# A change to a kernel

A Trainium2 kernel in raw Bass. Each change is traced through the code before it is run; then its result is given, and at the end why.

## The inputs

From the reference program:

~~~python
D_MODEL = 1024
BATCH = 1
SEQ = 128
DEPTH = 1
DEC_BATCH = 1
DEC_SEQ = 512
PAST_LEN = 128
F32 = jnp.float32
GRID_W = 64
EPS = 1e-6
FNET_W = 256
FNET_GROUPS = 4
LRU_W = 256
LRU_BLOCKS = 4
LRU_CONV = 4
LRU_C = 8.0
SC_W = 256
SC_CONV = 3
MLA_HEADS = 8
Q_LORA = 384
KV_LORA = 256
NOPE = 64
ROPE = 32
V_DIM = 64
QK_DIM = NOPE + ROPE
MLA_OUT = MLA_HEADS * V_DIM
N_FREQ = ROPE // 4
ROPE_BASE = 10000.0
ATTN_SCALE = QK_DIM ** -0.5
Q_BLOCK = 128
N_BRANCH = 4
IN_WIDTHS = (FNET_W, LRU_W, LRU_W, SC_W, SC_W, SC_W, Q_LORA, KV_LORA, ROPE)
D_IN = FNET_W + 2 * LRU_W + 3 * SC_W + Q_LORA + KV_LORA + ROPE
N_GROUPS = 4
EXP_PER_GROUP = 8
N_EXPERTS = N_GROUPS * EXP_PER_GROUP
TOP_K = 2
D_EXPERT = 256
kernel_name = 'hybrid_diffusion_prefix_trunk_step'
~~~

The reference program's inputs, by name, type and shape:

~~~text
x_prompt: float32 [1, 128, 1024]
x_sample: float32 [1, 512, 1024]
cache_ckv: float32 [1, 1, 128, 256]
cache_krope: float32 [1, 1, 128, 32]
state_rglru: float32 [1, 1, 2, 256]
c: float32 [1, 1024]
c_ctx: float32 [1024]
norm1_g: float32 [1, 1024]
norm2_g: float32 [1, 1024]
w_ada: float32 [1, 1024, 6144]
b_ada: float32 [1, 6144]
w_in: float32 [1, 1024, 2208]
lru_conv: float32 [1, 4, 256]
lru_wa: float32 [1, 2, 4, 64, 64]
lru_ba: float32 [1, 2, 256]
lru_wx: float32 [1, 2, 4, 64, 64]
lru_bx: float32 [1, 2, 256]
lru_lam: float32 [1, 2, 256]
sc_conv: float32 [1, 3, 256]
g_qa: float32 [1, 384]
w_qb: float32 [1, 384, 8, 96]
g_kva: float32 [1, 256]
w_kvb: float32 [1, 256, 8, 128]
g_qn: float32 [1, 96]
g_kn: float32 [1, 96]
w_pf: float32 [1, 256, 1024]
w_pl: float32 [1, 256, 1024]
w_ps: float32 [1, 256, 1024]
w_pm: float32 [1, 512, 1024]
w_gate: float32 [1, 1024, 4096]
w_out: float32 [1, 1024, 1024]
w_gr: float32 [1, 1024, 4]
b_gr: float32 [1, 4]
w_er: float32 [1, 1024, 32]
b_er: float32 [1, 32]
w1: float32 [1, 32, 1024, 256]
w3: float32 [1, 32, 1024, 256]
w2: float32 [1, 32, 256, 1024]
~~~

## The kernel

This version passes the check below. Parts that the changes do not touch are left out, as marked.

~~~python
from contextlib import ExitStack
import numpy as np
import concourse.bass as bass
from concourse import mybir
P = 128
D = 1024
KD = D // P
NLAT = 512
NCTX = 128
NT = NLAT + NCTX
TT = NT // P
LT = NLAT // P
# ... lines 13 to 15 left out
H = 8
NOPE, ROPE, VD = 64, 32, 64
QK = NOPE + ROPE
# ... lines 19 to 25 left out
ADA = 6 * D // P
ADA_CHUNKS = 12
NG, NE8, NE = 4, 8, 32
FE = 256
C = 80
NX = (2 * NT - 1) // C
CHUNKS = NE + NX
# ... lines 33 to 43 left out
EW = KD * 2 * FE + 2 * D
W13 = KD * 2 * FE
# ... lines 46 to 62 left out
TINY, NTINY = columns([("ss1", TT), ("ss2", TT), ("ssq", 2 * TT), ("sskr", KT), ("rs", 16), ("mhalf", 10),
                       ("sp4", 4), ("nsp4", 4), ("lm", 4), ("lr", 4), ("ls", 4), ("lp", 4), ("lq", 4), ("hb", 8),
                       ("fin", 4), ("gcol", 1), ("mx", 2), ("nmx", 2), ("rsum", 2), ("rinv", 2), ("wt", 2 * TT),
                       ("pause", 4)])
Z_NAMES = ["xl0", "xl1", "c0", "c1", "xs0", "xs1", "gl0", "gl1", "b0", "b1", "uf0", "uf1"]
FRONT = [("ada_a", 1)] + [(f"xt{k}", 1) for k in range(KD)]
# ... lines 69 to 76 stand in the diff
JOB = {n: i for i, (n, _) in enumerate(FRONT)}
def filled_count(name):
    return sum(not n.startswith("ada") for n, _ in FRONT[:JOB[name] + 1])
def drained_count(n):
# ... lines 81 to 91 stand in the diff
    with ctx:
        def sb(name, n, dt=F32):
            return ctx.enter_context(nc.sbuf_tensor(name, [P, n], dt))
        def sem(name):
            return ctx.enter_context(nc.semaphore(name))
        def view(t, at, *shape):
            v = t[:, at:at + int(np.prod(shape))]
            if len(shape) == 1:
                return v
            names = "abcd"[:len(shape)]
# ... lines 102 to 107 stand in the diff
        xg = view(r_w, TT * D, 2, D)
        wide = view(r_w, (TT + 2) * D, D)
        yab = view(r_w, 0, 2, 2, D)
# ... lines 111 to 120 left out
        y_sb = view(r_b, 0, 2, D)
        xgT = view(r_b, 2 * D, 2, KD, C)
# ... lines 123 to 131 left out
        o_tok = view(r_c, 4 * NT, TT, H * VD)
        wexp = [r_a[:, 0:EW], r_c[:, 0:EW]]
        r_t = sb("r_t", 2 * H * QK)
# ... lines 135 to 141 stand in the diff
        qkv_tok = view(r_v, 0, TT, QKV)
        v_sb = view(r_v, 0, KT, H * VD)
        kr_tok = view(sb("r_kr", KT * ROPE), 0, KT, ROPE)
# ... lines 145 to 172 left out
        scond = view(sb("scond", 2 * KD), 0, KD, 2)
        ada = view(sb("ada", ADA * 2), 0, ADA, 2)
        mod1 = view(sb("mod1", KD * 2), 0, KD, 2)
        rowsrc = view(sb("rowsrc", 8 * KD), 0, 8, KD)
        rowsT = sb("rowsT", P)
# ... lines 178 to 183 left out
        chunk_tok = ints[:, tok0:tok0 + CHUNKS]
# ... lines 185 to 200 left out
        def col(name, i=0, n=1):
            return cols[:, COLS[name][0] + i:COLS[name][0] + i + n]
# ... lines 203 to 206 left out
        def tiny(name, i=0, n=None):
            lo, hi = TINY[name]
            return tinys[:, lo + i:(lo + i + n) if n else hi]
        def spread(ap, axis, n):
            v = ap.unsqueeze(axis)
            shape = list(v.shape)
            shape[axis] = n
            return v.broadcast_to(shape)
        ident, tri = const("ident"), const("tri")
# ... lines 216 to 225 left out
        ada_used = sem("ada_used")
        filled = sem("front_filled")
# ... lines 228 to 236 left out
        s_mod1 = sem("mod1_ready")
# ... lines 238 to 252 left out
        s_kss = sem("head_squares")
        s_krs = sem("head_sums")
# ... lines 255 to 260 stand in the diff
        s_nmx = sem("max_ready")
        s_prob = sem("probs_ready")
        s_T = sem("probT_filled")
        s_pT = sem("probT_ready")
        s_V = sem("pv_filled")
        s_o = sem("o_ready")
# ... lines 267 to 294 left out
        w13_loaded = [sem(f"w13_loaded{i}") for i in range(2)]
        w2_loaded = [sem(f"w2_loaded{i}") for i in range(2)]
        xg_loaded = [sem(f"xg_loaded{i}") for i in range(2)]
        s_xT = sem("xgT_filled")
        s_xTd = sem("xgT_ready")
        s_A = sem("hidden_filled")
        s_eth = sem("expert_tanh")
        s_e1 = sem("expert_gated")
        s_hT = sem("hidden_ready")
        s_Y = sem("y_filled")
        s_ya = sem("y_half_act")
        s_yd = sem("y_half_dve")
        y_stored = [sem(f"y_stored{i}") for i in range(2)]
# ... lines 308 to 311 left out
        x_T, x_Td, x_A, x_th, x_g, x_h = (sem("x_filledT"), sem("x_readyT"), sem("x_hidden"), sem("x_tanh"),
# ... lines 313 to 317 left out
            def step(ins):
                n[0] += 1
                ins.then_inc(s, 1)
                eng.wait_ge(s, n[0])
            return step
        def take(eng, name):
            eng.wait_ge(filled, filled_count(name))
            return psum[:, JOB[name] % 4, :]
        def drain(name):
            return drained[JOB[name] % 4]
        def wait_drained(eng, *names):
            for name in names:
                eng.wait_ge(drain(name), drained_count(JOB[name]))
        def ring_wait(eng, name):
            n = USE[name]
            eng.wait_ge(ring_loaded[n % 2], 16 * (n // 2 + 1))
            return wring[n % 2]
        block = ctx.enter_context(nc.Block())
        @block.sync
        def _(sp):
            def load(name, dst, src):
                sp.dma_start(dst, src).then_inc(loaded[name], 16)
            def ring_free(name):
# ... lines 341 to 344 left out
                if before.startswith("ada"):
                    sp.wait_ge(ada_used, int(before[3:]) + 1)
                else:
                    last = {"win0": "c1", "win1": "gl1", "win2": "uf1", "dft": "fy1", "qkvA": "qkv4",
                            "qkvB": "qkv4", "wkv": "vk5", "wq": "q4"}[before]
                    sp.wait_ge(filled, filled_count(last))
            def ring(name, src):
                ring_free(name)
                n = USE[name]
                sp.dma_start(wring[n % 2][:, 0:src.shape[1]], src).then_inc(ring_loaded[n % 2], 16)
            x_dram = a["x"].rearrange("(t p) d -> p t d", p=P)
            for s in (y_stored[0], y_stored[1], x_st):
                sp.sem_inc(s, 16)
# ... lines 358 to 368 left out
            ring("ada2", a["w_ada"][2])
            ring("ada3", a["w_ada"][3])
            for i in range(3):
                ring(f"win{i}", a["w_in"][i])
# ... lines 373 to 382 stand in the diff
                sp.dma_start(wb[:, s], a["w_br"][bass.ds(m + s, 1), :, :]
                             .rearrange("a p (k n) -> (a p) k n", k=10)).then_inc(wb_loaded[s], 16)
            sp.wait_ge(s_yl, 2)
            for s in range(2):
                ring_free(f"gate{s}")
# ... lines 388 to 390 left out
            wait_drained(sp, "ct4")
            sp.dma_start(out["krope"], kr_tok[:, LT, :]).then_inc(s_out, 16)
            sp.dma_start(out["ckv"].rearrange("p (k t) -> p k t", k=2), ckvT[:, :, NLAT:NT]).then_inc(s_out, 16)
            sp.wait_ge(s_rowsT, 1)
            sp.dma_start(rows_d.rearrange("i (k p) -> (i k) p", p=P), rowsT[0:8 * KD, :]).then_inc(s_rowsd, 16)
            sp.wait_ge(s_oTd, 4)
            for s in range(2):
                sp.dma_start(wexp[s][:, 0:W13], a["w_e"][s, :, 0:W13]).then_inc(w13_loaded[s], 16)
                sp.dma_start(wexp[s][:, W13:EW], a["w_e"][s, :, W13:EW]).then_inc(w2_loaded[s], 16)
# ... lines 400 to 416 left out
            sp.dma_start(chunk_tok[0:C, 0:2], table_d.rearrange("(c p) a -> p (c a)", p=C)[:, 0:2],
                         allow_slow_non_contiguous=True) \
                .then_inc(s_tab[0], 16)
            sp.dma_start(chunk_tok[0:C, 2:CHUNKS], table_d.rearrange("(c p) a -> p (c a)", p=C)[:, 2:CHUNKS],
                         allow_slow_non_contiguous=True) \
                .then_inc(s_tab[1], 16)
            def store_y(c, s):
                sp.wait_ge(s_ya, c + (s + 3))
# ... lines 425 to 438 stand in the diff
            n_x = sp.value_load(xinfo[0:1, NX:NX + 1], min_val=0, max_val=NX)
            with sp.Fori(0, NX) as x:
                with sp.If(x < n_x):
                    sp.wait_ge(x_st, (x + 1) * 16)
                    sp.wait_ge(s_yzero, 16)
                    e = sp.value_load(xinfo[0:1, bass.ds(x, 1)], min_val=0, max_val=NE - 1)
                    sp.dma_start(wexp[0], a["w_e"][bass.ds(e, 1), :, :].rearrange("a p n -> (a p) n")) \
                        .then_inc(x_w, 16)
                    sp.dma_start(xtok_id[0:C, :], table_d.rearrange("(c p) a -> c p a", p=C)
                                 [bass.ds(x + NE, 1), :, :].rearrange("a p b -> (a p) b")).then_inc(x_idx, 16)
                    sp.wait_ge(x_yd, x + 1)
                    sp.dma_start(y_d.rearrange("(c p) d -> c p d", p=C)[bass.ds(x + NE, 1), :, :]
                                 .rearrange("a p d -> (a p) d"), y_sb[0:C, 0, :]).then_inc(x_st, 16)
# ... lines 452 to 456 left out
        def _(pe):
            mm, flip = nc.tensor.matmul, nc.tensor.transpose
            def begin(name):
                n = JOB[name]
                if n >= 4:
                    pe.wait_ge(drained[n % 4], drained_count(n - 4))
                return psum[:, n % 4, :]
# ... lines 464 to 481 stand in the diff
                o = begin(f"xt{k}")
                for t in range(TT):
                    ins = flip(o[:, t * P:(t + 1) * P], xtok[:, t, k * P:(k + 1) * P], ident)
                ins.then_inc(filled, 1)
            def wide_z(name):
                i = Z_NAMES.index(name)
                w = ring_wait(pe, f"win{i // 4}").rearrange("p (j k n) -> p j k n", j=4, k=KD)
                o = begin(name)
                for k in range(KD):
                    ins = both(o, w[:, i % 4, k, :], h1T[:, k, :], start=(k == 0), stop=(k == KD - 1))
                ins.then_inc(filled, 1)
            def lru_gates(d, j):
                for x in range(2):
# ... lines 495 to 497 left out
                    both(o, lruw[:, (d * 2 + x) * 2 + j, :], xc[:, j, :], start=True, stop=True).then_inc(filled, 1)
# ... lines 499 to 510 left out
            for t in range(TT):
# ... lines 512 to 515 left out
                ins.then_inc(filled, 1)
            wait_drained(pe, *[f"fa{t}" for t in range(TT)])
            w = ring_wait(pe, "dft").rearrange("p (t s n) -> p t s n", t=LT, s=2)
            wc = const("dftc").rearrange("p (s n) -> p s n", s=2)
            for j in range(2):
# ... lines 521 to 528 left out
                ins.then_inc(filled, 1)
            def qkv(t):
                o = begin(f"qkv{t}")
                for k in range(KD):
                    w = ring_wait(pe, "qkvA" if k < 4 else "qkvB")[:, (k % 4) * QKV:(k % 4 + 1) * QKV]
# ... lines 534 to 536 left out
                ins.then_inc(filled, 1)
            def latents_T(t):
                o = begin(f"ct{t}")
                pe.wait_ge(s_qn, t + 1)
                for i in range(CT):
                    ins = flip(o[:, i * P:(i + 1) * P], qkv_tok[:, t, i * P:(i + 1) * P], ident)
                ins.then_inc(filled, 1)
            qkv(0)
            for t in range(1, TT):
# ... lines 546 to 556 stand in the diff
                    wait_drained(pe, *[f"ct{u}" for u in range(TT)])
                    pe.wait_ge(loaded["ckv"], 16)
                w = ring_wait(pe, "wkv")[:, 0:2 * D].rearrange("p (k n) -> p k n", k=2)
                for k in range(2):
                    for n in range(2):
                        ins = mm(o[:, n * 512:(n + 1) * 512], ckvT[:, k, t * P:(t + 1) * P],
                                 w[:, k, n * 512:(n + 1) * 512], start=(k == 0), stop=(k == 1))
                ins.then_inc(filled, 1)
            def queries(t):
                o = begin(f"q{t}")
                w = ring_wait(pe, "wq")[:, 0:3 * H * QK].rearrange("p (k n) -> p k n", k=3)
# ... lines 568 to 571 left out
                ins.then_inc(filled, 1)
            def heads_T(name, n):
# ... lines 574 to 577 left out
                ins.then_inc(filled, 1)
# ... lines 579 to 603 left out
            for i, (h, t) in enumerate(UNITS):
                keys = [0, 1, 2, 3, 5] if t < LT else [4]
                pe.wait_ge(s_prob, i + 1)
                if i >= 1:
                    pe.wait_ge(s_pT, i)
                for j in range(len(keys)):
                    ins = flip(psum[:, 2, j * P:(j + 1) * P], prob[:, i % 2, j * P:(j + 1) * P], ident)
# ... lines 611 to 616 stand in the diff
                for j, kt in enumerate(keys):
                    ins = mm(psum[:, 3, (i % 2) * 512:(i % 2) * 512 + VD], probT[:, i % 2, j * P:(j + 1) * P],
                             v_sb[:, kt, h * VD:(h + 1) * VD], start=(j == 0), stop=(j == len(keys) - 1))
                ins.then_inc(s_V, 1)
            pe.wait_ge(s_o, len(UNITS))
            for p in range(4):
                for t in range(TT):
                    ins = flip(psum[:, p, t * P:(t + 1) * P], o_tok[:, t, p * P:(p + 1) * P], ident)
# ... lines 625 to 644 left out
            wo = [ring_wait(pe, "woutA"), ring_wait(pe, "woutB")]
# ... lines 646 to 672 left out
            for t in range(TT + 1):
                for u in range(min(t + 1, TT)):
                    ins = mm(psum[:, 1, t * NE:(t + 1) * NE], tri if u == t else ones[:, :], msum[:, u, :],
                             start=(u == 0), stop=(u == min(t, TT - 1)))
            ins.then_inc(s_pre, 1)
            def hidden(w, s):
# ... lines 679 to 685 stand in the diff
                w2 = w[:, W13:EW].rearrange("p (k n) -> p k n", k=2)
                for k in range(2):
                    for n in range(2):
                        ins = mm(y[0:C, n * 512:(n + 1) * 512], hT[:, s, k, :], w2[:, k, n * 512:(n + 1) * 512],
                                 start=(k == 0), stop=(k == 1))
                return ins
            def chunk_T(s):
# ... lines 693 to 716 stand in the diff
                    pe.wait_ge(x_in, (x + 1) * 16)
                    chunk_T(0).then_inc(x_T, 1)
                    pe.wait_ge(x_Td, x + 1)
                    pe.wait_ge(x_w, (x + 1) * 16)
                    hidden(wexp[0], 0).then_inc(x_A, 1)
                    pe.wait_ge(x_h, x + 1)
                    project(wexp[0], 0, psum[:, 2, :]).then_inc(x_Y, 1)
        @block.scalar
        def _(act):
            step = stepper(act, act_step)
            A = nc.scalar.activation
            act.wait_ge(loaded["cond"], 16)
            A(scond, cond, ACT.Tanh, scale=0.5).then_inc(s_aact, 1)
            act.wait_ge(s_lam, 1)
            A(tiny("lr"), tiny("lm"), ACT.Exp, scale=-1.0).then_inc(s_aact, 1)
            act.wait_ge(loaded["x"], 16)
            for t in range(TT):
                if t:
                    act.wait_ge(s_sq1, t)
                A(sqx, xtok[:, t, :], ACT.Square, scale=D ** -0.5, accum_out=tiny("ss1", t, 1)).then_inc(s_sq1, 1)
            act.wait_ge(s_mod1, 1)
            for k in range(0, KD, 2):
                o = take(act, f"xt{k}")
                A(h1T[:, k, 0:NLAT], o[:, 0:NLAT], ACT.Identity, bias=ada[:, k, 0:1], scale=mod1[:, k, 0:1])
                A(h1T[:, k, NLAT:NT], o[:, NLAT:NT], ACT.Identity, bias=ada[:, k, 1:2],
                  scale=mod1[:, k, 1:2]).then_inc(drain(f"xt{k}"), 1)
            def copy_z(n):
                o = take(act, n)
                kind, j = n[:-1], int(n[-1])
                if kind == "xl":
                    A(xl_pad[:, j, XLAT:XLAT + NLAT], o[:, 0:NLAT], ACT.Copy)
                    A(xl_pad[:, j, XCTX:XCTX + NCTX], o[:, NLAT:NT], ACT.Copy).then_inc(drain(n), 1)
# ... lines 749 to 751 left out
                A({"gl": gl, "c": c_sb, "b": b_sb, "uf": uf}[kind][:, j, :], o[:, 0:NT], ACT.Copy) \
                    .then_inc(drain(n), 1)
            def lru_act(n):
# ... lines 755 to 758 left out
                A(lt[:, 0, :], o[:, 0:NT], ACT.Tanh, bias=tiny("hb", n, 1), scale=0.5) \
                    .then_inc(drain(f"l{d}{j}r"), 1)
                o = take(act, f"l{d}{j}i")
                A(lt[:, 1, :], o[:, 0:NT], ACT.Tanh, bias=tiny("hb", 4 + n, 1), scale=0.5) \
                    .then_inc(drain(f"l{d}{j}i"), 1)
# ... lines 764 to 766 left out
                A(lt[:, 3, :], lt[:, 2, :], ACT.Square).then_inc(s_lact, 1)
            def lru_root(n):
                act.wait_ge(s_ldve, 3 * n + 1)
                A(lt[:, 3, :], lt[:, 3, :], ACT.Sqrt, scale=0.25).then_inc(s_lact, 1)
# ... lines 771 to 777 left out
            for j in range(2):
                act.wait_ge(s_gpoly, j + 1)
                A(yf[:, j, :], yf[:, j, :], ACT.Tanh, scale=GELU_C).then_inc(s_gtanh, 1)
# ... lines 781 to 796 left out
            def keys_act(t):
# ... lines 798 to 800 left out
                A(sqbuf[:, 0:H * NOPE], o[:, 0:H * NOPE], ACT.Square).then_inc(s_kss, 1)
                A(v_sb[:, t, :], o[:, 512:1024], ACT.Copy).then_inc(drain(f"vk{t}"), 1)
            def keys_T(t):
                o = take(act, f"kt{t}")
                A(kT[0:QK, :, t * P:(t + 1) * P], o[0:QK, :].rearrange("p (h n) -> p h n", h=H), ACT.Copy) \
                    .then_inc(drain(f"kt{t}"), 1)
            def queries_act(t):
                o = take(act, f"q{t}")
                act.wait_ge(s_krs, KT + t)
                A(sqbuf[:, :], o[:, 0:H * QK], ACT.Square).then_inc(s_kss, 1)
            wait_drained(act, "ct4")
# ... lines 812 to 829 left out
            for i in range(len(UNITS)):
                if i % 2:
# ... lines 832 to 835 left out
                    A(probT[:, 1, 0:w], psum[:, 2, 0:w], ACT.Copy).then_inc(s_pT, 1)
                if i + 2 < len(UNITS):
                    exps(i + 2)
            for p in (0, 2):
                act.wait_ge(s_oT, p + 1)
                A(oT[:, p, :], psum[:, p, 0:NT], ACT.Copy).then_inc(s_oTd, 1)
            act.sem_inc(s_gth, 2)
            with act.Fori(0, KD - 1, 2) as m:
                for g in range(8):
                    act.wait_ge(s_G, m * 4 + (g + 1))
                    act.wait_ge(s_mrg, m * 4 + (g + 1))
                    A(gth[:, g % 2, :], psum[:, (2 * g) % 4, 0:NT], ACT.Tanh, scale=0.5).then_inc(s_gth, 1)
# ... lines 848 to 853 left out
            for t in range(TT):
                act.wait_ge(s_ht, t + 1)
                A(h2T[:, :, t * P:(t + 1) * P], psum[:, 2 + t % 2, :].rearrange("p (k n) -> p k n", k=KD), ACT.Copy) \
                    .then_inc(s_htd, 1)
            act.wait_ge(s_rexp, 1)
            A(r("e4"), r("e4"), ACT.Exp).then_inc(s_ract, 1)
            act.wait_ge(s_rexp, 2)
            A(r("ed"), r("ed"), ACT.Exp).then_inc(s_ract, 1)
            act.wait_ge(s_slot, 2)
            act.sem_inc(s_ya, 2)
# ... lines 864 to 883 stand in the diff
            with act.Fori(0, NX) as x:
                with act.If(x < n_x):
# ... lines 886 to 892 stand in the diff
        def _(dve):
            v = nc.vector
# ... lines 895 to 902 left out
            v.tensor_scalar(scond, scond, 0.5, None, ALU.mult).then_inc(s_scond, 1)
# ... lines 904 to 925 left out
            v.tensor_scalar(tiny("hb"), col("ba", 0, 8), 0.5, None, ALU.mult).then_inc(s_sp, 1)
            dve.wait_ge(s_set, 4)
            v.tensor_tensor(tiny("gcol")[0:NOPE, :], col("gq")[0:NOPE, :], col("gk")[0:NOPE, :], ALU.mult)
# ... lines 929 to 941 stand in the diff
            for k in range(1, KD, 2):
                o = take(dve, f"xt{k}")
                v.tensor_scalar(h1T[:, k, 0:NLAT], o[:, 0:NLAT], mod1[:, k, 0:1], ada[:, k, 0:1], ALU.mult, ALU.add)
                v.tensor_scalar(h1T[:, k, NLAT:NT], o[:, NLAT:NT], mod1[:, k, 1:2], ada[:, k, 1:2],
                                ALU.mult, ALU.add).then_inc(drain(f"xt{k}"), 1)
            def conv(src, width, taps, w, dst, lat, cx, done):
# ... lines 948 to 956 left out
                v.scalar_tensor_tensor(out=dst[:, NLAT:NT], in0=src[:, at + k:at + k + NCTX], scalar=w(k),
                                       in1=convt[:, at:at + NCTX], op0=ALU.mult, op1=ALU.add).then_inc(done, 1)
# ... lines 959 to 962 left out
            for j in range(2):
# ... lines 964 to 966 left out
                v.tensor_tensor(cs_pad[:, j, SCTX:SCTX + NCTX], o[:, NLAT:NT], c_sb[:, j, NLAT:NT], ALU.mult) \
                    .then_inc(drain(f"xs{j}"), 1)
# ... lines 969 to 976 left out
            def lru_dve(n):
# ... lines 978 to 986 left out
                if d == 0:
# ... lines 988 to 993 left out
                    dve.sem_inc(s_ldve, 1)
                else:
# ... lines 996 to 1004 left out
                    dve.sem_inc(s_ldve, 1)
# ... lines 1006 to 1017 left out
            for t in range(TT):
                o = take(dve, f"fa{t}")
                v.tensor_copy(af[:, t, :], o[:, 0:512]).then_inc(drain(f"fa{t}"), 1)
            for j in range(2):
                o = take(dve, f"fy{j}")
                v.tensor_copy(yf[:, j, :], o[:, 0:NT]).then_inc(drain(f"fy{j}"), 1)
            def latents(t):
                o = take(dve, f"qkv{t}")
                dve.wait_ge(s_ssq, t + 1)
                v.tensor_copy(qkv_tok[:, t, :], o[:, 0:QKV]).then_inc(drain(f"qkv{t}"), 1)
# ... lines 1028 to 1033 left out
            def take_latents(t):
                o = take(dve, f"ct{t}")[:, 0:CT * P].rearrange("p (i n) -> p i n", i=CT)
                v.tensor_tensor(qcT[:, :, t * P:(t + 1) * P], o[:, 0:3, :], spread(col("g_qa", 0, 3), 2, P), ALU.mult)
                v.tensor_tensor(ckvT[:, :, t * P:(t + 1) * P], o[:, 3:CT, :], spread(col("g_kva", 0, 2), 2, P),
                                ALU.mult).then_inc(drain(f"ct{t}"), 1)
# ... lines 1039 to 1042 left out
            take_latents(TT - 1)
            dve.wait_ge(s_ksq, 1)
            step(v.tensor_reduce(tiny("sskr"), rot.rearrange("p a n -> p (a n)")[:, 0:KT * ROPE]
# ... lines 1046 to 1063 stand in the diff
                    dve.wait_ge(filled, filled_count(f"kt{t - 2}"))
                dve.wait_ge(s_kss, t + 1)
                v.tensor_copy(tokbuf[:, b, :, 0:NOPE], o[:, 0:512].rearrange("p (h n) -> p h n", h=H)) \
                    .then_inc(drain(f"vk{t}"), 1)
# ... lines 1068 to 1077 left out
            def queries_dve(t):
                n = KT + t
                o, b = take(dve, f"q{t}"), n % 2
                dve.wait_ge(filled, filled_count(f"kt{n - 2}" if n - 2 < KT else f"qt{n - 2 - KT}"))
                dve.wait_ge(s_kss, n + 1)
                v.tensor_copy(tokbuf[:, b, :, :], o[:, 0:H * QK].rearrange("p (h n) -> p h n", h=H)) \
                    .then_inc(drain(f"q{t}"), 1)
# ... lines 1085 to 1090 left out
            def take_queries(t):
                o = take(dve, f"qt{t}")
                v.tensor_scalar(qT[0:QK, :, t * P:(t + 1) * P], o[0:QK, :].rearrange("p (h n) -> p h n", h=H),
                                tiny("gcol")[0:QK, :], None, ALU.mult).then_inc(drain(f"qt{t}"), 1)
# ... lines 1095 to 1109 left out
            for i, (h, t) in enumerate(UNITS):
                if i % 2 == 0:
# ... lines 1112 to 1115 left out
                    v.tensor_copy(probT[:, 0, 0:w], psum[:, 2, 0:w]).then_inc(s_pT, 1)
                if i + 2 < len(UNITS):
                    maxima(i + 2)
                dve.wait_ge(s_prob, i + 1)
                step(v.reciprocal(tiny("rinv", i % 2, 1), tiny("rsum", i % 2, 1)))
# ... lines 1121 to 1126 stand in the diff
            dve.sem_inc(s_mrg, 2)
            with dve.Fori(0, KD - 1, 2) as m:
                for g in range(8):
                    s, b = divmod(g, 4)
                    dve.wait_ge(s_gth, m * 4 + (g + 3))
                    dve.wait_ge(s_R, m * 4 + (g + 1))
                    v.scalar_tensor_tensor(out=acc if b == 0 else gtmp, in0=gth[:, g % 2, :], scalar=1.0,
                                           in1=psum[:, (2 * g + 1) % 4, 0:NT], op0=ALU.add, op1=ALU.mult) \
# ... lines 1135 to 1176 left out
                step(v.tensor_reduce(r("mm"), eq, AX.X, ALU.max))
                step(v.tensor_tensor(hot, eq, spread(r("mm"), 2, n), ALU.is_equal))
            step(v.tensor_reduce(r("gmax"), lg[:, :, 0:NG], AX.X, ALU.max))
            v.tensor_tensor(r3("e4", NG), lg[:, :, 0:NG], spread(r("gmax"), 2, NG), ALU.subtract).then_inc(s_rexp, 1)
# ... lines 1181 to 1184 left out
            for g in range(NG):
                v.tensor_tensor(r3("mul", NE)[:, :, g * NE8:(g + 1) * NE8], lg[:, :, NG + g * NE8:NG + (g + 1) * NE8],
                                spread(r3("og", NG)[:, :, g], 2, NE8), ALU.mult).then_inc(s_part, 1)
# ... lines 1188 to 1233 left out
            step(v.tensor_tensor(r3("cmp", NE), spread(r("incl"), 1, NX),
                                 spread(const("xio"), 2, NE), ALU.is_le))
            step(v.tensor_reduce(r("xe"), r3("cmp", NE), AX.X, ALU.add))
            step(v.tensor_scalar(r("xe"), r("xe"), float(NE - 1), None, ALU.min))
            step(v.tensor_copy(xinfo[:, 0:NX], r("xe")))
# ... lines 1239 to 1256 stand in the diff
                    gate(x_th, x + 1, x_g, x + 1, 0, x_h)
            dve.wait_ge(loaded["g2r"], 16)
# ... lines 1259 to 1267 left out
        def _(pool):
            g = nc.gpsimd
            step = stepper(pool, pool_step)
            def rstd(x, n, done, add_eps=True):
                if add_eps:
                    step(g.tensor_scalar(x, x, EPS, None, ALU.add))
                g.tensor_tensor(x, x, tiny("mhalf", 0, n), ALU.pow).then_inc(done, 1)
# ... lines 1275 to 1283 left out
            pool.wait_ge(s_mod1, 1)
# ... lines 1285 to 1340 left out
            def gather(dst, idx, done):
                pool.indirect_dma_start(dst, None, h2_d, bass.IndirectOffsetOnAxis(ap=idx, axis=0)).then_inc(done, 16)
# ... lines 1343 to 1351 left out
            with pool.Fori(2, NE - 1, 2) as c:
                for s in range(2):
                    pool.wait_ge(s_xT, c + (s - 1))
# ... lines 1355 to 1363 stand in the diff
                    pool.wait_ge(x_idx, (x + 1) * 16)
                    pause(2)
                    gather(xg[0:C, 0, :], xtok_id[0:C, :], x_in)
            for s in range(2):
                pool.wait_ge(y_stored[s], 8 * NE + 16)
# ... lines 1369 to 1404 left out
def kernel(x_prompt, x_sample, cache_ckv, cache_krope, state_rglru, c, c_ctx,
# ... lines 1406 to 1432 left out
    gate = f(w_gate)[0].reshape(KD, P, 4, KD, P)
# ... lines 1434 to 1449 left out
        "w_kv": _tiles(cat([wkvb[:, :, :NOPE].reshape(KVL, -1), wkvb[:, :, NOPE:].reshape(KVL, -1)], axis=1), None),
        "w_q": _tiles(f(w_qb)[0].reshape(QL, -1), None),
# ... lines 1452 to 1458 left out
    ins, given = {}, {}
# ... lines 1460 to 1462 left out
        ins[name] = nc.dram_tensor(f"in_{name}", list(v.shape), F32, kind="ExternalInput").ap()
# ... lines 1464 to 1470 left out
~~~

## The check

Each version is built for the chip and then run in the instruction-level simulator with its race detector on. The run must end, and the outputs must be finite and agree with the reference within bounds. A version can fail by a data race, a semaphore race, a deadlock, NaN or inf, wrong values, a read of memory that it has not written, or a refusal by the build. The simulator fills memory that was never written with NaN and refuses most reads of bytes that still belong to an earlier tile.

## Change 1, to the kernel above

~~~diff
--- before.py
+++ after.py
@@ -69,8 +69,7 @@
 FRONT += [(n, 1) for n in ("xl0", "xl1", "c0", "c1", "xs0", "xs1", "gl0", "gl1", "l00r", "l00i", "b0", "l01r", "l01i",
                            "b1", "l10r", "l10i", "uf0", "l11r", "l11i", "uf1",
                            "fa0", "fa1", "fa2", "fa3", "fa4", "fy0", "fy1",
-                           "qkv0", "qkv1", "ct0", "qkv2", "ct1", "qkv3", "ct2", "qkv4", "ct3", "ct4",
-                           "ada_b", "rt")]
+                           "qkv0", "qkv1", "ct0", "qkv2", "ct1", "qkv3", "ct2", "qkv4", "ct3", "ct4")]
 FRONT += [("vk0", 2), ("vk1", 2), ("kt0", 1), ("vk2", 2), ("kt1", 1), ("vk3", 2), ("kt2", 1), ("vk4", 2), ("kt3", 1),
           ("vk5", 2), ("kt4", 1), ("q0", 1), ("kt5", 1), ("q1", 1), ("qt0", 1), ("q2", 1), ("qt1", 1), ("q3", 1),
           ("qt2", 1), ("q4", 1), ("qt3", 1), ("qt4", 1)]
@@ -81,11 +80,12 @@
     return sum(d for i, (_, d) in enumerate(FRONT[:n + 1]) if i % 4 == n % 4)
 LAST_IN_SLOT = [drained_count(max(i for i in range(len(FRONT)) if i % 4 == s)) for s in range(4)]
 RING_USES = [f"ada{i}" for i in range(4)] + ["win0", "win1", "win2", "dft", "qkvA", "qkvB"]
-RING_USES += [f"ada{i}" for i in range(4, ADA_CHUNKS)] + ["wkv", "wq"]
+RING_USES += ["wkv", "wq"] + [f"ada{i}" for i in range(4, ADA_CHUNKS)]
 RING_USES += [f"gate{i}" for i in range(KD)] + ["woutA", "woutB"]
 USE = {n: i for i, n in enumerate(RING_USES)}
 GATE0 = USE["gate0"]
 UNITS = [(h, t) for h in range(H) for t in range(TT)]
+ROWS_UNIT = 36
 BRANCH = [(0, 2), (2, 4), (4, 6), (6, 10)]
 def build(nc, a, out):
     ctx = ExitStack()
@@ -102,6 +102,8 @@
             return v.rearrange(f"p ({' '.join(names)}) -> p {' '.join(names)}",
                                **{x: s for x, s in zip(names[1:], shape[1:])})
         psum = ctx.enter_context(nc.psum_tensor("psum", [P, 4, 1024], F32))
+        ada_o = psum[:, 3, 960:1024]
+        rows_o = psum[0:8 * KD, 3, 640:640 + P]
         r_w = sb("r_w", 2 * RING)
         wring = [r_w[:, 0:RING], r_w[:, RING:2 * RING]]
         h2 = view(r_w, 0, TT, D)
@@ -135,7 +137,7 @@
         uf = view(r_t, 0, 2, NT)
         tokbuf = view(r_t, 0, 2, H, QK)
         hT = view(r_t, 0, 2, 2, C)
-        gate_e = view(r_t, 4 * C, 2, C)
+        gate_e = view(r_t, 4 * C, 2, 2, C)
         sqbuf = sb("sqbuf", H * QK)
         r_v = sb("r_v", 5 * QKV)
         sqx = view(r_v, 0, D)
@@ -255,6 +257,7 @@
         s_hr = sem("head_rstd")
         s_qsc = sem("q_scaled")
         s_tok = sem("tokbuf_ready")
+        s_rt = sem("rowsT_filled")
         s_rowsT = sem("rowsT_ready")
         s_rowsd = sem("rows_stored")
         s_S = sem("scores_filled")
@@ -373,10 +376,10 @@
             ring("dft", a["dft"])
             ring("qkvA", a["w_qkv"][0])
             ring("qkvB", a["w_qkv"][1])
+            ring("wkv", a["w_kv"])
+            ring("wq", a["w_q"])
             for i in range(4, ADA_CHUNKS):
                 ring(f"ada{i}", a["w_ada"][i])
-            ring("wkv", a["w_kv"])
-            ring("wq", a["w_q"])
             def gate_weights(m, s):
                 sp.dma_start(wring[(GATE0 + s) % 2], a["w_gate"][bass.ds(m + s, 1), :, :]
                              .rearrange("a p n -> (a p) n")).then_inc(ring_loaded[(GATE0 + s) % 2], 16)
@@ -425,14 +428,26 @@
                 sp.wait_ge(s_yd, c + (s + 3))
                 sp.dma_start(y_d.rearrange("(c p) d -> c p d", p=C)[bass.ds(c + s, 1), :, :]
                              .rearrange("a p d -> (a p) d"), y_sb[0:C, s, :]).then_inc(y_stored[s], 16)
-            with sp.Fori(0, NE - 3, 2) as c:
+            def expert_part(e, s, lo, hi, done):
+                sp.dma_start(wexp[s][:, lo:hi], a["w_e"][bass.ds(e, 1), :, lo:hi].rearrange("a p n -> (a p) n")) \
+                    .then_inc(done[s], 16)
+            def next_w13(c, s):
+                sp.wait_ge(s_A, c + (s + 2))
+                expert_part(c + (s + 3), 1 - s, 0, W13, w13_loaded)
+            def next_w2(c, s):
+                sp.wait_ge(s_Y, c + (s + 1))
+                expert_part(c + (s + 2), s, W13, EW, w2_loaded)
+            next_w13(-1, 0)
+            with sp.Fori(0, NE - 5, 2) as c:
                 for s in range(2):
-                    w_next = a["w_e"][bass.ds(c + (s + 2), 1), :, :].rearrange("a p n -> (a p) n")
-                    sp.wait_ge(s_A, c + (s + 1))
-                    sp.dma_start(wexp[s][:, 0:W13], w_next[:, 0:W13]).then_inc(w13_loaded[s], 16)
-                    sp.wait_ge(s_Y, c + (s + 1))
-                    sp.dma_start(wexp[s][:, W13:EW], w_next[:, W13:EW]).then_inc(w2_loaded[s], 16)
+                    next_w2(c, s)
                     store_y(c, s)
+                    next_w13(c, s)
+            next_w2(NE - 4, 0)
+            store_y(NE - 4, 0)
+            next_w13(NE - 4, 0)
+            next_w2(NE - 4, 1)
+            store_y(NE - 4, 1)
             for s in range(2):
                 store_y(NE - 2, s)
             sp.wait_ge(s_slot, 2)
@@ -464,18 +479,17 @@
             def both(o, w, x, **flags):
                 mm(o[:, 0:NLAT], w, x[:, 0:NLAT], **flags)
                 return mm(o[:, NLAT:NT], w, x[:, NLAT:NT], **flags)
-            def modulation(o, first, last):
-                for ch in range(first, last):
-                    w = ring_wait(pe, f"ada{ch}").rearrange("p (k n) -> p k n", k=KD)
-                    for j in range(4):
-                        m = (ch - first) * 4 + j
-                        for k in range(KD):
-                            ins = mm(o[:, 2 * m:2 * m + 2], w[:, k, j * P:(j + 1) * P], scond[:, k, :],
-                                     start=(k == 0), stop=(k == KD - 1))
+            def modulation(o, m):
+                ch, j = divmod(m, 4)
+                w = ring_wait(pe, f"ada{ch}").rearrange("p (k n) -> p k n", k=KD)
+                for k in range(KD):
+                    ins = mm(o, w[:, k, j * P:(j + 1) * P], scond[:, k, :], start=(k == 0), stop=(k == KD - 1))
+                if j == 3:
                     ins.then_inc(ada_used, 1)
             o = begin("ada_a")
             pe.wait_ge(s_scond, 1)
-            modulation(o, 0, 4)
+            for m in range(16):
+                modulation(o[:, 2 * m:2 * m + 2], m)
             pe.wait_ge(loaded["consts"], 16)
             pe.wait_ge(s_xhat, TT)
             for k in range(KD):
@@ -546,11 +560,6 @@
                 qkv(t)
                 latents_T(t - 1)
             latents_T(TT - 1)
-            o = begin("ada_b")
-            modulation(o, 4, ADA_CHUNKS)
-            o = begin("rt")
-            pe.wait_ge(s_mod1, 2)
-            flip(o[0:8 * KD, 0:P], rowsrc.rearrange("p i k -> p (i k)"), ident).then_inc(filled, 1)
             def keys_values(t):
                 o = begin(f"vk{t}")
                 if t == 0:
@@ -611,6 +620,11 @@
                 ins.then_inc(s_T, 1)
                 if i + 2 < len(UNITS):
                     scores(i + 2)
+                if i < ADA - 16:
+                    modulation(ada_o[:, 2 * i:2 * i + 2], 16 + i)
+                if i == ROWS_UNIT:
+                    pe.wait_ge(s_mod1, 2)
+                    flip(rows_o, rowsrc.rearrange("p i k -> p (i k)"), ident).then_inc(s_rt, 1)
                 pe.wait_ge(s_pT, i + 1)
                 if i >= 2:
                     pe.wait_ge(s_o, i - 1)
@@ -679,7 +693,7 @@
                 wv = w[:, 0:W13].rearrange("p (k n) -> p k n", k=KD)
                 for f in range(4):
                     for k in range(KD):
-                        ins = mm(psum[:, 1, f * C:(f + 1) * C], wv[:, k, f * P:(f + 1) * P], xgT[:, s, k, :],
+                        ins = mm(psum[:, 1, s * 512 + f * C:s * 512 + (f + 1) * C], wv[:, k, f * P:(f + 1) * P], xgT[:, s, k, :],
                                  start=(k == 0), stop=(k == KD - 1))
                 return ins
             def project(w, s, y):
@@ -693,24 +707,36 @@
                 for k in range(KD):
                     ins = flip(psum[:, 0, k * P:k * P + C], xg[0:C, s, k * P:(k + 1) * P], ident[0:C, 0:C])
                 return ins
+            def first_product(c, s):
+                pe.wait_ge(w13_loaded[1 - s], c * 8 + 16 * (s + 1))
+                pe.wait_ge(s_xTd, c + (s + 2))
+                hidden(wexp[1 - s], 1 - s).then_inc(s_A, 1)
+            def last_product(c, s):
+                pe.wait_ge(w2_loaded[s], c * 8 + 16)
+                pe.wait_ge(s_hT, c + (s + 1))
+                pe.wait_ge(s_ya, c + (s + 1))
+                pe.wait_ge(s_yd, c + (s + 1))
+                project(wexp[s], s, psum[:, 2 + s, :]).then_inc(s_Y, 1)
             pe.wait_ge(s_slot, 2)
             pe.wait_ge(xg_loaded[0], 16)
             chunk_T(0).then_inc(s_xT, 1)
-            with pe.Fori(0, NE - 1, 2) as c:
+            pe.wait_ge(w13_loaded[0], 16)
+            pe.wait_ge(s_xTd, 1)
+            hidden(wexp[0], 0).then_inc(s_A, 1)
+            pe.wait_ge(xg_loaded[1], 16)
+            chunk_T(1).then_inc(s_xT, 1)
+            with pe.Fori(0, NE - 3, 2) as c:
                 for s in range(2):
-                    pe.wait_ge(w13_loaded[s], c * 8 + 16)
-                    pe.wait_ge(s_xTd, c + (s + 1))
-                    hidden(wexp[s], s).then_inc(s_A, 1)
-                    pe.wait_ge(xg_loaded[1 - s], c * 8 + 16 * (s + 1))
-                    chunk_T(1 - s).then_inc(s_xT, 1)
-                    pe.wait_ge(w2_loaded[s], c * 8 + 16)
-                    pe.wait_ge(s_hT, c + (s + 1))
-                    pe.wait_ge(s_ya, c + (s + 1))
-                    pe.wait_ge(s_yd, c + (s + 1))
-                    project(wexp[s], s, psum[:, 2 + s, :]).then_inc(s_Y, 1)
+                    first_product(c, s)
+                    pe.wait_ge(xg_loaded[s], c * 8 + 32)
+                    chunk_T(s).then_inc(s_xT, 1)
+                    last_product(c, s)
+            first_product(NE - 2, 0)
+            last_product(NE - 2, 0)
+            last_product(NE - 2, 1)
             pe.wait_ge(s_ya, NE + 2)
             pe.wait_ge(s_yd, NE + 2)
-            pe.wait_ge(s_xTd, NE + 1)
+            pe.wait_ge(s_xTd, NE)
             n_x = pe.value_load(xinfo[0:1, NX:NX + 1], min_val=0, max_val=NX)
             with pe.Fori(0, NX) as x:
                 with pe.If(x < n_x):
@@ -864,20 +890,30 @@
             def take_T(s, done):
                 A(xgT[:, s, :, :], psum[:, 0, :].rearrange("p (k n) -> p k n", k=KD)[:, :, 0:C], ACT.Copy) \
                     .then_inc(done, 1)
-            def tanh_a(done):
-                A(gate_e, psum[:, 1, 0:2 * C].rearrange("p (f n) -> p f n", f=2), ACT.Tanh, scale=0.5) \
-                    .then_inc(done, 1)
+            def tanh_a(s, done):
+                A(gate_e[:, s], psum[:, 1, s * 512:s * 512 + 2 * C].rearrange("p (f n) -> p f n", f=2), ACT.Tanh,
+                  scale=0.5).then_inc(done, 1)
+            def take_y_left(c, s):
+                act.wait_ge(s_Y, c + (s + 1))
+                act.wait_ge(y_stored[s], c * 8 + 16)
+                A(y_sb[0:C, s, 0:512], psum[0:C, 2 + s, 0:512], ACT.Copy).then_inc(s_ya, 1)
             act.wait_ge(s_xT, 1)
             take_T(0, s_xTd)
-            with act.Fori(0, NE - 1, 2) as c:
+            act.wait_ge(s_A, 1)
+            tanh_a(0, s_eth)
+            act.wait_ge(s_xT, 2)
+            take_T(1, s_xTd)
+            with act.Fori(0, NE - 3, 2) as c:
                 for s in range(2):
-                    act.wait_ge(s_A, c + (s + 1))
-                    tanh_a(s_eth)
-                    act.wait_ge(s_xT, c + (s + 2))
-                    take_T(1 - s, s_xTd)
-                    act.wait_ge(s_Y, c + (s + 1))
-                    act.wait_ge(y_stored[s], c * 8 + 16)
-                    A(y_sb[0:C, s, 0:512], psum[0:C, 2 + s, 0:512], ACT.Copy).then_inc(s_ya, 1)
+                    act.wait_ge(s_A, c + (s + 2))
+                    tanh_a(1 - s, s_eth)
+                    act.wait_ge(s_xT, c + (s + 3))
+                    take_T(s, s_xTd)
+                    take_y_left(c, s)
+            act.wait_ge(s_A, NE)
+            tanh_a(1, s_eth)
+            for s in range(2):
+                take_y_left(NE - 2, s)
             for s in range(2):
                 act.wait_ge(y_stored[s], 8 * NE + 16)
             n_x = act.value_load(xinfo[0:1, NX:NX + 1], min_val=0, max_val=NX)
@@ -886,7 +922,7 @@
                     act.wait_ge(x_T, x + 1)
                     take_T(0, x_Td)
                     act.wait_ge(x_A, x + 1)
-                    tanh_a(x_th)
+                    tanh_a(0, x_th)
                     act.wait_ge(x_Y, x + 1)
                     A(y_sb[0:C, 0, :], psum[0:C, 2, :], ACT.Copy).then_inc(x_yd, 1)
         @block.vector
@@ -929,13 +965,12 @@
             dve.wait_ge(s_rstd1, 1)
             for t in range(TT):
                 v.tensor_scalar(xtok[:, t, :], xtok[:, t, :], tiny("ss1", t, 1), None, ALU.mult).then_inc(s_xhat, 1)
-            def take_modulation(name, first, n, used):
+            def take_modulation(o, first, n, used):
                 dve.wait_ge(ada_used, used)
-                o = psum[:, JOB[name] % 4, 0:2 * n].rearrange("p (m c) -> p m c", c=2)
-                v.tensor_tensor(ada[:, first:first + n, :], o, spread(col("b_ada", first, n), 2, 2), ALU.add) \
-                    .then_inc(drain(name), 1)
-                wait_drained(dve, name)
-            take_modulation("ada_a", 0, 16, 4)
+                return v.tensor_tensor(ada[:, first:first + n, :], o.rearrange("p (m c) -> p m c", c=2),
+                                       spread(col("b_ada", first, n), 2, 2), ALU.add)
+            take_modulation(psum[:, JOB["ada_a"] % 4, 0:32], 0, 16, 4).then_inc(drain("ada_a"), 1)
+            wait_drained(dve, "ada_a")
             v.scalar_tensor_tensor(out=mod1, in0=ada[:, 8:16, :], scalar=1.0, in1=spread(col("g1", 0, KD), 2, 2),
                                    op0=ALU.add, op1=ALU.mult).then_inc(s_mod1, 1)
             dve.wait_ge(s_mod1, 1)
@@ -1046,18 +1081,15 @@
                                  .rearrange("p (t n) -> p t n", n=ROPE), AX.X, ALU.add))
             v.tensor_scalar(tiny("sskr"), tiny("sskr"), 1.0 / QK, EPS, ALU.mult, ALU.add).then_inc(s_ksq, 1)
             dve.wait_ge(s_ksq, 2)
-            take_modulation("ada_b", 16, 32, ADA_CHUNKS)
-            for i in range(2):
-                for w, at_ in ((0, 16), (6, 40)):
-                    v.tensor_scalar(rowsrc[:, w + i, :], ada[:, at_:at_ + KD, i], 0.5, None, ALU.mult)
-                v.scalar_tensor_tensor(out=rowsrc[:, 2 + i, :], in0=ada[:, 32:40, i], scalar=1.0,
-                                       in1=col("g2", 0, KD), op0=ALU.add, op1=ALU.mult)
-                ins = v.tensor_copy(rowsrc[:, 4 + i, :], ada[:, 24:32, i])
-            ins.then_inc(s_mod1, 1)
-            o = take(dve, "rt")
-            v.tensor_copy(rowsT[0:8 * KD, :], o[0:8 * KD, 0:P]).then_inc(drain("rt"), 1)
-            wait_drained(dve, "rt")
-            dve.sem_inc(s_rowsT, 1)
+            def residual_rows():
+                step(take_modulation(ada_o, 16, 32, ADA_CHUNKS))
+                for i in range(2):
+                    for w, at_ in ((0, 16), (6, 40)):
+                        v.tensor_scalar(rowsrc[:, w + i, :], ada[:, at_:at_ + KD, i], 0.5, None, ALU.mult)
+                    v.scalar_tensor_tensor(out=rowsrc[:, 2 + i, :], in0=ada[:, 32:40, i], scalar=1.0,
+                                           in1=col("g2", 0, KD), op0=ALU.add, op1=ALU.mult)
+                    ins = v.tensor_copy(rowsrc[:, 4 + i, :], ada[:, 24:32, i])
+                ins.then_inc(s_mod1, 1)
             def keys_dve(t):
                 o, b = take(dve, f"vk{t}"), t % 2
                 if t >= 2:
@@ -1121,6 +1153,11 @@
                 dve.wait_ge(s_V, i + 1)
                 v.tensor_scalar(o_tok[:, t, h * VD:(h + 1) * VD], psum[:, 3, (i % 2) * 512:(i % 2) * 512 + VD],
                                 tiny("rinv", i % 2, 1), None, ALU.mult).then_inc(s_o, 1)
+                if i == ROWS_UNIT - 4:
+                    residual_rows()
+                if i == ROWS_UNIT:
+                    dve.wait_ge(s_rt, 1)
+                    v.tensor_copy(rowsT[0:8 * KD, :], rows_o).then_inc(s_rowsT, 1)
             for p in (1, 3):
                 dve.wait_ge(s_oT, p + 1)
                 v.tensor_copy(oT[:, p, :], psum[:, p, 0:NT]).then_inc(s_oTd, 1)
@@ -1239,18 +1276,25 @@
             v.tensor_copy(xinfo[:, NX:NX + 1], r("incl")[:, NE - 1:NE]).then_inc(s_slot, 1)
             def gate(tanh, n_t, gated, n_g, hs, done):
                 dve.wait_ge(tanh, n_t)
-                a_, u_ = (psum[:, 1, i * 2 * C:(i + 1) * 2 * C].rearrange("p (f n) -> p f n", f=2) for i in range(2))
-                v.scalar_tensor_tensor(out=gate_e, in0=gate_e, scalar=1.0, in1=a_, op0=ALU.add, op1=ALU.mult) \
+                a_, u_ = (psum[:, 1, hs * 512 + i * 2 * C:hs * 512 + (i + 1) * 2 * C]
+                          .rearrange("p (f n) -> p f n", f=2) for i in range(2))
+                v.scalar_tensor_tensor(out=gate_e[:, hs], in0=gate_e[:, hs], scalar=1.0, in1=a_, op0=ALU.add, op1=ALU.mult) \
                     .then_inc(gated, 1)
                 dve.wait_ge(gated, n_g)
-                v.tensor_tensor(hT[:, hs, :, :], gate_e, u_, ALU.mult).then_inc(done, 1)
+                v.tensor_tensor(hT[:, hs, :, :], gate_e[:, hs], u_, ALU.mult).then_inc(done, 1)
             dve.sem_inc(s_yd, 2)
-            with dve.Fori(0, NE - 1, 2) as c:
+            def take_y_right(c, s):
+                dve.wait_ge(s_Y, c + (s + 1))
+                dve.wait_ge(y_stored[s], c * 8 + 16)
+                v.tensor_copy(y_sb[0:C, s, 512:1024], psum[0:C, 2 + s, 512:1024]).then_inc(s_yd, 1)
+            gate(s_eth, 1, s_e1, 1, 0, s_hT)
+            with dve.Fori(0, NE - 3, 2) as c:
                 for s in range(2):
-                    gate(s_eth, c + (s + 1), s_e1, c + (s + 1), s, s_hT)
-                    dve.wait_ge(s_Y, c + (s + 1))
-                    dve.wait_ge(y_stored[s], c * 8 + 16)
-                    v.tensor_copy(y_sb[0:C, s, 512:1024], psum[0:C, 2 + s, 512:1024]).then_inc(s_yd, 1)
+                    gate(s_eth, c + (s + 2), s_e1, c + (s + 2), 1 - s, s_hT)
+                    take_y_right(c, s)
+            gate(s_eth, NE, s_e1, NE, 1, s_hT)
+            for s in range(2):
+                take_y_right(NE - 2, s)
             n_x = dve.value_load(xinfo[0:1, NX:NX + 1], min_val=0, max_val=NX)
             with dve.Fori(0, NX) as x:
                 with dve.If(x < n_x):
@@ -1355,9 +1399,7 @@
                     step_in_loop(g.tensor_copy(now_tok[s][0:C, :], chunk_tok[0:C, bass.ds(c + s, 1)]), c + (s - 1),
                                  s)
                     gather(xg[0:C, s, :], now_tok[s][0:C, :], xg_loaded[s])
-            pool.wait_ge(s_xT, NE - 1)
-            gather(xg[0:C, 0, :], chunk_tok[0:C, NE:NE + 1], xg_loaded[0])
-            pool.wait_ge(s_xT, NE + 1)
+            pool.wait_ge(s_xT, NE)
             n_x = pool.value_load(xinfo[0:1, NX:NX + 1], min_val=0, max_val=NX)
             with pool.Fori(0, NX) as x:
                 with pool.If(x < n_x):
~~~

### Trace

1. The hunks in order.
 - FRONT drops `ada_b` and `rt`; later jobs move two PSUM slots.
 - RING_USES puts `wkv`, `wq` before ada4..11; `ROWS_UNIT = 36` is new.
 - `ada_o = psum[:, 3, 960:1024]` and `rows_o = psum[0:64, 3, 640:768]` are new views.
 - `gate_e` gains an s axis; semaphore `s_rt` is new.
 - SP reorders the ring loads and splits expert loads into `next_w13` and `next_w2`.
 - PE: `modulation` handles one m per call; the front's `ada_b` and `rt` calls leave; attention gains modulation and the rows flip; `hidden` writes by `s * 512`; the expert loop is skewed.
 - ACT: `tanh_a` takes s; the loop is skewed and its tail peeled.
 - DVE: `take_modulation`, `residual_rows`, the rows copy, `gate` by hs, and a skewed loop.
 - Pool: the extra gather into xg slot 0 goes, and the last wait becomes `s_xT >= NE`.

2. Does the ring still turn? Positions are wkv 10, wq 11, ada4 12 and so on, with two slots. The `last` map gives qkvA and qkvB `qkv4`, wkv `vk5`, wq `q4`. ada4 follows wkv by two and waits for vk5; ada5 waits for q4; ada6 waits `ada_used >= 5`. PE raises ada_used at j == 3, so m = 19 (unit 3) frees ada4. m = 47 comes at unit 31. DVE waits for 12 after unit 32's output, so this wait is reachable.

3. Is slot 3 free at the first modulation? FRONT now has 68 jobs: 9 + 20 + 7 + 10 + 22. qt4 is 67, slot 3. PE has passed `pe.wait_ge(s_prob, i + 1)` at unit 0. Those probabilities need maxima on DVE and exps on ACT, queued after the front drains. The opening waits at 579-603 are left out, but this chain already covers the printed drains.

4. PSUM banks in attention. Each index of psum is two 2 KiB banks. `psum[:, 3, (i % 2) * 512 ...]` puts odd units in slot 3's second half, columns 512 to 575. ada_o at 960 and rows_o at 640 lie in that same bank. Does `start=True` damage a group there? Each eight-matmul modulation closes before the PV group begins on the same in-order PE, and clearing bits leaves data. No loss of values.

5. Can two engines meet in that bank? At unit 2, PE waits s_prob 3 and s_pT 2, flips, runs scores(4), then writes ada_o columns 4:6. DVE reads unit 1's output from the same bank after s_V 2 and raises s_o to 2. The preceding PE wait on s_o, at unit 2, is `pe.wait_ge(s_o, i - 1)`, only 1, and it stands after the modulation. s_pT 2 is raised by ACT, for probT slot 1, and no printed ACT wait ahead of it covers DVE's read. The printed lines give no order; `scores` is left out, so a wait inside it is unseen.

6. The other direction: at unit 32 DVE reads ada_o, while PE's unit 33 writes PV into the same bank behind s_o 32, raised by unit 31. The ada_o read comes after unit 32's output, so nothing printed holds PV 33 back. The rows copy after unit 36 against PV 37 has the same shape. The Trainium skill's PSUM page says a TensorE write and a VectorE access to one bank and quadrant collide even at disjoint columns, without arbitration. These are unordered bank accesses.

7. Expert weights: does each slot get its own expert? In `next_w13(c, s)` the expert is c + s + 3 and the buffer 1 - s. For c = 0, s = 0: expert 3, slot 1, s_A >= 2. For c = 0, s = 1: expert 4, slot 0, s_A >= 3. Even c keeps parity. The prologue is `next_w13(-1, 0)`: s_A >= 1, expert 2, slot 1 - 0 = 1. Expert 2 is even and belongs in slot 0, which hidden(wexp[0], 0) has just released.

8. What does that load meet? wexp[1][:, 0:W13] was filled with expert 1 by `for s in range(2)`. PE then runs chunk_T(1) and first_product(0, 0), which waits `w13_loaded[1] >= 16`, already supplied by the first load, and reads wexp[1]. The new DMA starts once s_A reaches 1, before that product. It moves 128 rows of 16 KiB, 2 MiB, so at the listed rates it takes about 5 µs, over the PE reads. No semaphore orders write against read. This is a data race in SBUF. The wait for 16 is also no longer ordered with the second increment.

9. What follows? first_product(0, 1) waits `w13_loaded[0] >= 0 + 32`. Slot 0 has 16 from the first load. Its next increment is next_w13(0, 1), which waits s_A >= 3, and s_A 3 is that very first_product. PE and SP would then wait for ever. The hang lies behind the race of step 8 in time.

10. Loop ends. SP's Fori ends at c = 26; next_w13(26, 1) loads expert 30 into slot 0, and the tail loads w2 of 30, w13 of 31 and w2 of 31. PE's loop ends at c = 28; first_product(30, 0) handles expert 31, and two last products make 32. ACT and DVE make 32 tanhs and gates. s_xT ends at 32, matching NE.

11. gate_e and hidden: r_t holds 2·8·96 = 1536 columns; hT takes 320 and gate_e 320 from 320, so 640 fit. hidden writes four times 80 = 320 columns within one bank per s. The gate of slot 1 and the product of slot 0 use different banks. The skewed product for the same slot comes after a last_product waiting on s_hT, so its readers are finished.

12. Ranking: step 6 and step 5 stand first in time, if the detector counts banks; step 8 is independent of that and is forced by the printed prologue on any ordinary schedule; step 9's hang is certain but later. Both earlier finds are unordered accesses to memory. The forecast is a data race, with a hang as the main alternative.

Verdict before the run: it fails with a data race (chance of passing: 3 in 100).

### Result

The version failed with a data race.

~~~text
PsumBankConflict: PSUM bank conflict (core 0): DVE READ(psum) and the earlier PE WRITE(psum) both use PSUM bank 7, partitions 0-31, and nothing orders them: the earlier instruction is PE instruction #710 and engine DVE is only synchronized with PE instructions through #697.
Prior Instruction I-1256 :  PE Matmult out=[dt.float32@psum_set+4036:[[4096, 128], [1, 2]]] in=[dt.float32@scond_set+12:[[16, 128], [1, 2]], dt.float32@r_w_set+3328:[[8192, 128], [1, 128]]] start_tensor_calc=False stop_tensor_calc=False tile_size=(128, 128) tile_position=(0, 0) 
Current Instruction I-3800 : DVE TensorScalarPtr wait:S[pv_filled]>=2 out=[dt.float32@r_c_set+3072:[[6420, 128], [1, 64]]] in=[dt.float32@psum_set+3584:[[4096, 128], [1, 64]], dt.float32@tinys_set+100:[[115, 128], [1, 1]]] op0=AluOpType.mult reverse0=False op1=AluOpType.bypass reverse1=False apply_transpose=False is_tensor_scalar_addr=False is_scalar_tensor_tensor=False is_tensor_tensor_scan=False negate_second_output=False  update:S[o_ready]++1
~~~

## Trying a fix

Step 5 found it: PE #710 writes element 4036, column 964 of slot 3, `ada_o` for unit 2; I-3800 reads unit 1's output at 3584 in bank 7, synchronized only through #697. Step 6 names the reverse pair and rows copy; step 8 the wrong `next_w13(-1, 0)`. All need repair.

~~~diff
--- before.py
+++ after.py
@@ -86,5 +86,5 @@
 GATE0 = USE["gate0"]
 UNITS = [(h, t) for h in range(H) for t in range(TT)]
-ROWS_UNIT = 36
+ROWS_UNIT = 37
 BRANCH = [(0, 2), (2, 4), (4, 6), (6, 10)]
 def build(nc, a, out):
@@ -438,5 +438,5 @@
                 sp.wait_ge(s_Y, c + (s + 1))
                 expert_part(c + (s + 2), s, W13, EW, w2_loaded)
-            next_w13(-1, 0)
+            next_w13(-2, 1)
             with sp.Fori(0, NE - 5, 2) as c:
                 for s in range(2):
@@ -621,12 +621,13 @@
                 if i + 2 < len(UNITS):
                     scores(i + 2)
-                if i < ADA - 16:
-                    modulation(ada_o[:, 2 * i:2 * i + 2], 16 + i)
+                pe.wait_ge(s_pT, i + 1)
+                if i >= 2:
+                    pe.wait_ge(s_o, i - 1)
+                if i % 2 and i < ADA - 16:
+                    for m in (i - 1, i):
+                        modulation(ada_o[:, 2 * m:2 * m + 2], 16 + m)
                 if i == ROWS_UNIT:
                     pe.wait_ge(s_mod1, 2)
                     flip(rows_o, rowsrc.rearrange("p i k -> p (i k)"), ident).then_inc(s_rt, 1)
-                pe.wait_ge(s_pT, i + 1)
-                if i >= 2:
-                    pe.wait_ge(s_o, i - 1)
                 for j, kt in enumerate(keys):
                     ins = mm(psum[:, 3, (i % 2) * 512:(i % 2) * 512 + VD], probT[:, i % 2, j * P:(j + 1) * P],
@@ -1152,11 +1153,11 @@
                 step(v.reciprocal(tiny("rinv", i % 2, 1), tiny("rsum", i % 2, 1)))
                 dve.wait_ge(s_V, i + 1)
-                v.tensor_scalar(o_tok[:, t, h * VD:(h + 1) * VD], psum[:, 3, (i % 2) * 512:(i % 2) * 512 + VD],
-                                tiny("rinv", i % 2, 1), None, ALU.mult).then_inc(s_o, 1)
-                if i == ROWS_UNIT - 4:
+                if i == ROWS_UNIT - 6:
                     residual_rows()
                 if i == ROWS_UNIT:
                     dve.wait_ge(s_rt, 1)
                     v.tensor_copy(rowsT[0:8 * KD, :], rows_o).then_inc(s_rowsT, 1)
+                v.tensor_scalar(o_tok[:, t, h * VD:(h + 1) * VD], psum[:, 3, (i % 2) * 512:(i % 2) * 512 + VD],
+                                tiny("rinv", i % 2, 1), None, ALU.mult).then_inc(s_o, 1)
             for p in (1, 3):
                 dve.wait_ge(s_oT, p + 1)
~~~

Bank 7 is now written only in odd units, behind the `s_o` wait that covers unit i - 2, and each extra DVE read there precedes the `s_o` increment that PV 33 or PV 39 awaits. The 32 modulations fit units 1 to 31. `next_w13(-2, 1)` loads expert 2 into slot 0 after `s_A` 1. The counts close; the risk lies in left-out waits, likely those that open attention, and in another hidden fault. Chance of passing: 80 in 100.

The patched version passed the check.

The patch passed, so the repaired version is free of the reported conflict in the simulator; it was not run on a chip. It cures the fault with real order, not by quieting the check. It gives up the modulation of even units and its place ahead of the `s_pT` and `s_o` waits, and it moves the rows flip to unit 37. Unit 1 passes no `s_o` wait, since `i >= 2` guards it, and needs none: no earlier unit puts its output in bank 7. No run tested the reverse-direction hunks or `next_w13(-2, 1)` alone.

## Why change 1 failed

The rule, from the Trainium skill's PSUM page, is that two engines must be ordered per bank and quadrant, even at disjoint columns. Before the change, modulation wrote a FRONT slot guarded by `begin` and `drain`.

The second fault, found by reading, has its own rule: a refill goes to the slot whose last reader the wait covers. Before the change SP waited `s_A` at c + s + 1 and refilled `wexp[s]`.

A run on the chip could give wrong output: the page reports PSUM_COLLISION and wrong read data when such accesses overlap.

The trace in hindsight. Step 5 decided it, and its pair is the reported one. It left `scores` open as unseen; the message settles that nothing there orders the pair. It calls the `s_o` wait of unit 2 preceding, though that wait stands after the modulation; no printed `s_o` wait of the attention loop has been passed by then. Step 12's condition on counting banks is settled too. Step 6's later conflicts were not reached by the failing run; the patched version orders them.

Steps 7 to 9 named a second fault. Their arithmetic holds, but no run reported it: the failing run stopped at the earlier conflict, and the patched version mends both faults at once. Step 8's claim that the DMA starts before the product rests on timing; the missing order does not.

To carry over. When work is moved into spare columns of a PSUM bank that another engine still reads, check for each write that a wait already passed covers that engine's last read of the bank in the quadrants written, and the reverse for each added read, not only the columns.
